# A change to a kernel

A Trainium2 kernel in Tile. Each change is traced through the code before it is run; then its result is given, and at the end why.

## The inputs

From the reference program:

~~~python
D_MODEL = 1024
BATCH = 1
SEQ = 1024
DEPTH = 1
MEM_LEN = 256
N_MLSTM_HEADS = 4
MLSTM_HEAD_DIM = 128
MLSTM_WIDTH = N_MLSTM_HEADS * MLSTM_HEAD_DIM
CONV_WIDTH = 4
MLSTM_CHUNK = 128
N_DIFF_HEADS = 4
DIFF_QK_DIM = 64
DIFF_V_DIM = 2 * DIFF_QK_DIM
DIFF_WIDTH = N_DIFF_HEADS * DIFF_V_DIM
Q_BLOCK = 128
N_MEM_HEADS = 4
MEM_HEAD_DIM = 128
MEM_WIDTH = N_MEM_HEADS * MEM_HEAD_DIM
MIX_WIDTH = MLSTM_WIDTH + DIFF_WIDTH + MEM_WIDTH
IN_WIDTHS = (MLSTM_WIDTH, MLSTM_WIDTH, MLSTM_WIDTH,
             2 * N_DIFF_HEADS * DIFF_QK_DIM, 2 * N_DIFF_HEADS * DIFF_QK_DIM, DIFF_WIDTH, DIFF_WIDTH,
             MEM_WIDTH, MEM_WIDTH)
IN_WIDTH = 4608
NORM_EPS = 1e-6
_first_inputs = first_inputs
_narrow_inputs = first_inputs
CHUNK = 64
LEFT_CHUNKS = 8
BAND = (LEFT_CHUNKS + 1) * CHUNK
ATT_HEADS = 8
ATT_HEAD_DIM = 64
ATT_WIDTH = ATT_HEADS * ATT_HEAD_DIM
MAX_REL_DIST = 128
SGU_CHUNK = 128
SGU_GROUPS = 4
SGU_WIDTH = 512
SGU_GROUP_DIM = SGU_WIDTH // SGU_GROUPS
def setup_inputs(seed=0):
    out = dict(first_inputs(seed))
    for name, value in second_inputs(seed + 1).items():
        if name != "x":
            out[name + "_2"] = value
    for name, value in third_inputs(seed + 2).items():
        if name != "x":
            out[name + "_3"] = value
    return out
def setup_inputs(seed=0):
    import zlib
    import numpy as np
    out = dict(_drawn_inputs(seed))
    spreads = {}
    factors = {}
    for name, (base, spread) in spreads.items():
        noise = np.random.default_rng([zlib.crc32(name.encode()), seed]).standard_normal(out[name].shape)
        drawn = base * np.exp(spread * noise) if base else spread * noise
        out[name] = __import__('jax').numpy.asarray(drawn.astype(out[name].dtype))
    for name, factor in factors.items():
        out[name] = (out[name] * factor).astype(out[name].dtype)
    return out
~~~

## The kernel

This version passes the check below. Parts that the changes do not touch are left out, as marked.

~~~python
from contextlib import ExitStack
import numpy as np
import concourse.bass as bass
import concourse.tile as tile
from concourse import mybir
F32 = mybir.dt.float32
F32R = mybir.dt.float32r
BF = mybir.dt.bfloat16
I32 = mybir.dt.int32
AF = mybir.ActivationFunctionType
OP = mybir.AluOpType
AX = mybir.AxisListType
PSUM = bass.MemoryType.PSUM
DRAM = bass.MemoryType.DRAM
NEG = -1.0e30
EPS = 1e-6
PRIO_E = 300
LEAD = dict(norm_g=1, norm_mix_2=3, norm_ffn_2=3, norm_mix_g_3=3, norm_mlp_g_3=3)
# ... lines 19 to 25 stand in the diff
_VECS = [
    ("norm_g", 8), ("conv_b", 4), ("mnorm_g", 4), ("skip_m", 4), ("dnorm_g", 4), ("mem_norm_g", 8),
    ("final_g", 8), ("conv_w", 16), ("norm_mix_2", 8), ("b_gate_2", 16), ("norm_ffn_2", 8),
    ("norm_final_2", 8), ("norm_mix_g_3", 8), ("lru_conv_w_3", 16), ("lru_conv_b_3", 4),
    ("lru_gate_a_b_3", 4), ("lru_gate_x_b_3", 4), ("lru_a_param_3", 4), ("cc_conv_b_3", 16),
    ("cc_ln_g_3", 4), ("cc_ln_b_3", 4), ("out_norm_lru_g_3", 4), ("out_norm_cc_g_3", 4),
    ("norm_mlp_g_3", 8), ("norm_final_g_3", 8),
]
_VOFF = {}
_o = 0
for _n, _c in _VECS:
    _VOFF[_n] = (_o, _c)
    _o += _c
NV = _o
class Weights:
    def __init__(self, K, ap):
        self.K, self.ap = K, ap
        self.n = ap.shape[0]
        self.loaded = self.split = self.given = 0
        self.raw, self.parts, self.paged = {}, {}, {}
    def load_to(self, i):
        K = self.K
        while self.loaded < min(i, self.n):
            t = self.paged.pop(self.loaded, lambda: K.wr.tile([128, 1024], F32, name="wraw"))()
            K.nc.sync.dma_start(t, self.ap[self.loaded])
            self.raw[self.loaded] = t
            self.loaded += 1
    def split_to(self, i):
        K = self.K
        while self.split < min(i, self.n):
            j = self.split
            self.load_to(j + 1)
            r = self.raw.pop(j)
            s = K.ws.tile([128, 2, 1024], F32R, name="wsplit")
            K.nc.scalar.copy(s[:, 0, :], r)
            K.nc.vector.tensor_sub(s[:, 1, :], r, s[:, 0, :].bitcast(F32))
            self.parts[j] = s
            self.split += 1
            self.load_to(j + 1 + K.wr_bufs)
    def take(self, n):
        j = self.given
        self.load_to(j + 2 * n)
        self.given = self.split = j + n
        return [self.raw.pop(j + i) for i in range(n)]
    def get(self, ahead=1):
        j = self.given
        self.given += 1
        self.split_to(j + 1 + ahead)
        return self.parts.pop(j)
class Kern:
    wr_bufs = 2
    ws_bufs = 4
    pages = 28
    def __init__(self, tc, A):
        self.tc, self.nc, self.A = tc, tc.nc, A
        self.sides = []
    def spawn(self, g):
        self.sides.append(g)
        return g
    def tick(self):
        for s in list(self.sides):
            try:
                next(s)
            except StopIteration:
                self.sides.remove(s)
    def finish(self, *gs):
        while any(g in self.sides for g in gs):
            self.tick()
    def behind(self, *ins):
        es = ExitStack()
        for i in ins:
            es.enter_context(self.tc.issue_after(i.ins))
        return es
    def page(self, shape=(128, 1024), dt=F32, name="pg"):
        return self.pg.tile(list(shape), dt, name=name, tag="pg")
    def xpage(self, shape=(128, 1024), dt=F32, name="px"):
        return self.px.tile(list(shape), dt, name=name, tag="px")
    def split_page(self):
        return self.page((128, 2, 512), F32R, "sp")
    def small(self, shape, dt=F32, name="sm", bufs=None):
# ... lines 106 to 115 left out
                sc = self.sc()
                yield sc[:, :512]
                yield sc[:, 512:]
    def tp(self):
        return self.ps_tp.tile([128, 512], F32, name="tp")
    def mm3(self, ps, w, woff, wn, x, xoff, xn, first, last):
        t = self.nc.tensor
        wh, wl = w[:, 0, woff:woff + wn], w[:, 1, woff:woff + wn]
        xh, xl = x[:, 0, xoff:xoff + xn], x[:, 1, xoff:xoff + xn]
        t.matmul(ps, wh, xh, start=first, stop=False)
        t.matmul(ps, wh, xl, start=False, stop=False)
        t.matmul(ps, wl, xh, start=False, stop=last)
    def split(self, dst, off, n, src, scale=None):
        nc = self.nc
        hi, lo = dst[:, 0, off:off + n], dst[:, 1, off:off + n]
        if scale is None:
            return nc.scalar.copy(hi, src), nc.vector.tensor_sub(lo, src, hi.bitcast(F32))
        return (nc.scalar.activation(hi, src, AF.Copy, scale=scale),
                nc.vector.scalar_tensor_tensor(lo, src, scale, hi.bitcast(F32), op0=OP.mult, op1=OP.subtract))
    def split2(self, dst, off, n, src):
        hi, lo = (d[:, off:off + n] for d in dst)
        self.nc.scalar.copy(hi, src)
        self.nc.vector.tensor_sub(lo, src, hi.bitcast(F32))
    def rsqrt(self, y, v, n, parts=128):
        nc = self.nc
        t = self.nsm.tile([128, 16], F32, name="rsq_t")[:parts, :n]
        nc.vector.tensor_scalar(t.bitcast(I32), v.bitcast(I32), 1, None, op0=OP.logical_shift_right)
        nc.vector.tensor_scalar(y.bitcast(I32), t.bitcast(I32), -1.0, 1597463007.0, op0=OP.mult, op1=OP.add)
        for _ in range(3):
            nc.vector.scalar_tensor_tensor(t, y, -0.5, y, op0=OP.mult, op1=OP.mult)
            nc.vector.tensor_mul(t, t, v)
            nc.vector.scalar_tensor_tensor(y, t, 1.5, y, op0=OP.add, op1=OP.mult)
    def square_sum(self, acc, src, first, scale=1.0, eng=None):
        nc = self.nc
        eng = eng or nc.vector
        if first:
            nc.scalar.activation(acc, src, AF.Square, scale=scale)
        else:
            t = self.half_tmp("sqt")
            nc.scalar.activation(t[:, :acc.shape[-1]], src, AF.Square, scale=scale)
            eng.tensor_add(acc, acc, t[:, :acc.shape[-1]])
    def half_tmp(self, name, dt=F32, bufs=2):
        return self.tmp.tile([128, 512], dt, name=name, tag="half")
    def sums_to_cols(self, ps, off, acc, n):
        for t in range(n):
            self.nc.tensor.matmul(ps[:, off + t:off + t + 1], acc[:, t * 128:(t + 1) * 128], self.ones[:, 0:1],
                                  start=True, stop=True)
    def bcast_cols(self, cols, n):
        ps = self.tp()
        for t in range(n):
            self.row_of(ps[:, t * 128:t * 128 + 128], cols[:, t:t + 1])
        return ps
    def row_of(self, out, col):
        self.nc.tensor.transpose(out, col.to_broadcast([128, 128]), self.ident)
    def gemm_fm(self, n_units, src, evict, halves=(0, 1), N=512, lag=1, gate=None, post=None, wait=None, ahead=True,
                group=0, behind=None):
        ws = []
        if group:
            bank, late = self.banks(), []
            def ends():
                while late:
                    evict(*late.pop(0))
            for h in halves:
                for g in range(0, lag, group):
                    us = range(g, min(g + group, lag))
                    while behind is not None and len(ws) == g and g not in behind:
                        yield
                    while len(ws) < us[-1] + 1:
                        with self.behind(*(behind[g] if behind is not None else ())):
                            ws.append(self.W.get(0))
                    if ahead and h == halves[-1] and us[-1] == lag - 1:
                        self.W.split_to(self.W.given + 1)
                    pss = [next(bank) for _ in us]
                    for k in range(8):
                        while wait is not None and (k, h) not in wait:
                            yield
                        for u in us:
                            self.mm3(pss[u - g], ws[u], k * 128, 128, src(k, h), 0, N, k == 0, k == 7)
                        if k == 7:
                            ends()
                        if k % 2 or len(us) > 2:
                            yield
                    late += [(u, h, pss[u - g]) for u in us]
                    if group > 3 or (h == halves[-1] and us[-1] == lag - 1):
                        with self.tc.high_priority(offset=PRIO_E):
                            ends()
                    yield
                    for u in us if post is not None and h == halves[-1] else ():
                        f = post(u)(u, ws[u])
                        yield
                        f()
            order = []
        else:
            order = [(u, h) for h in halves for u in range(min(lag, n_units))]
            ws = [self.W.get(0) for _ in range(lag)] if lag > 1 else []
        order += [(u, h) for u in range(lag, n_units) for h in halves]
        for i, (u, h) in enumerate(order):
            while gate is not None and not gate(u):
                yield
            if u >= len(ws):
                ws.append(self.W.get())
            elif i == lag + 1 and lag > 1 and ahead:
                self.W.split_to(self.W.given + 1)
            ps = self.mm()
            for k in range(8):
                while wait is not None and (k, h) not in wait:
                    yield
                self.mm3(ps[:, :N], ws[u], k * 128, 128, src(k, h), 0, N, k == 0, k == 7)
                if k == 3 and N == 512:
                    yield
            with self.tc.high_priority(offset=PRIO_E):
                evict(u, h, ps)
            yield
            f = post(u) if post is not None and h == 1 else None
            if f is not None:
                f = f(u, ws[u])
                yield
                f()
    def gemm_tm(self, n_pairs, src, n_tok, evict):
        for u in range(n_pairs):
            w = [self.W.get(), self.W.get()]
            for j in range(n_tok):
                ps = self.mm()
                for k in range(8):
                    x, off = src(k, j)
                    self.mm3(ps[:, :256], x, off, 128, w[k // 4], (k % 4) * 256, 256, k == 0, k == 7)
                with self.tc.high_priority(offset=PRIO_E):
                    evict(u, j, ps[:, :256])
                yield
    def gemm_out(self, src, nk, evict, by_half=False, gate=None):
        if by_half:
            ws = [self.W.get(0) for _ in range(4)]
            order = [(u, m, h) for h in (0, 1) for u in range(4) for m in (0, 1)]
        else:
            ws = []
            order = [(u, m, h) for u in range(4) for m in (0, 1) for h in (0, 1)]
        for i, (u, m, h) in enumerate(order):
            if u >= len(ws):
                ws.append(self.W.get())
            if by_half and i >= 10:
                self.W.split_to(self.W.given + (i - 8) // 2)
            while gate is not None and not gate(h):
                yield
            ps = self.mm()
            for k in range(nk):
                self.mm3(ps, ws[u], k * 256 + m * 128, 128, src(k, h), 0, 512, k == 0, k == nk - 1)
            with self.tc.high_priority(offset=PRIO_E):
                evict(2 * u + m, h, ps)
            yield
    def block_tokens(self, u, xs, gens, B, pages):
        nc = self.nc
        for k in range(4):
            B["B11", k], B["B21", k], B["B22", k] = xs[k, 0], xs[k + 4, 0], xs[k + 4, 1]
        def part(n, k, src):
            t = B[n, k] = pages[n]()
            self.split(t, 0, 512, src)
        for k in range(4):
            nc.vector.tensor_sub(u(k, 0), u(k, 1), u(k, 0))
            nc.gpsimd.tensor_sub(u(k, 1), u(k + 4, 1), u(k, 1))
            part("T1", k, u(k, 0))
            if k % 2:
                yield
        for k in range(4):
            nc.vector.tensor_sub(u(k + 4, 1), u(k + 4, 1), u(k, 0))
            nc.gpsimd.tensor_sub(u(k + 4, 0), u(k + 4, 0), u(k + 4, 1))
            part("T2", k, u(k + 4, 1))
            if k % 2:
# ... lines 283 to 376 left out
    def norm_gen(self, h, u, g, xs, acc, acc2=None, fg=None, r_d=None, lead=1, stay=False):
        nc = self.nc
        n2 = 8 if fg is not None else 4
        for _ in range(lead):
# ... lines 381 to 383 left out
        if fg is not None:
# ... lines 385 to 388 left out
        if fg is not None:
# ... lines 390 to 392 left out
        if fg is not None:
# ... lines 394 to 399 left out
        for k in range(8):
# ... lines 401 to 403 left out
            xs[k, h] = x
# ... lines 405 to 407 left out
        if fg is not None:
# ... lines 409 to 447 left out
    def v(self, name, k=None, n=1):
        o, c = _VOFF[name]
        return self.vec[:, o:o + c] if k is None else self.vec[:, o + k:o + k + n]
# ... lines 451 to 459 left out
        for _ in range(4):
# ... lines 461 to 474 left out
    def block1(self):
# ... lines 476 to 487 left out
        xs = {}
# ... lines 489 to 494 left out
        def x_gen(h):
# ... lines 496 to 503 left out
            yield from self.norm_gen(h, uu, v("norm_g"), xs, acc, lead=LEAD["norm_g"])
# ... lines 505 to 529 left out
        for _ in self.gemm_fm(4, lambda k, h: mview(k), ev_km, halves=(0,), N=256):
# ... lines 531 to 533 left out
        for _ in self.gemm_tm(2, lambda k, j: (mview(k), j * 128), 2, ev_vm):
# ... lines 535 to 545 left out
        src = lambda k, h: xs[k, h]
        for _ in self.gemm_fm(4, src, ev_xm, lag=LAG, wait=xs):
# ... lines 548 to 560 left out
        for _ in self.gemm_tm(2, lambda k, j: (xs[k, j // 4], (j % 4) * 128), 8, ev_om):
            self.tick()
        def ev_z(dst, name):
            def ev(u, h, ps):
# ... lines 565 to 568 left out
            return ev
        for d, n in ((self.szm_d, "szm"), (self.szc_d, "szc"), (self.szd_d, "szd")):
            for _ in self.gemm_fm(4, src, ev_z(d, n)):
# ... lines 572 to 585 left out
        def mem_lane(us):
            for u in us:
# ... lines 588 to 590 left out
        mh = [self.spawn(mem_lane(us)) for us in ((0, 2), (1, 3))]
        for _ in self.gemm_fm(4, src, ev_qc):
# ... lines 593 to 615 left out
        for _ in self.gemm_fm(12, src, ev_d, gate=lambda u: u < 6 or ("odd", u // 3 - 2) in self.have):
# ... lines 617 to 632 left out
        for d in (self.yc_d, self.ym_d):
# ... lines 634 to 636 left out
            if d is self.yc_d:
# ... lines 638 to 649 left out
    def seam(self, u, src, nk, ev_add, fg, g, spill=None, gate=None, stay=False):
        nc, v = self.nc, self.v
        xs = {}
        acc, acc2 = self.page(name="acc"), None
        if fg is not None:
# ... lines 655 to 657 left out
        def ev(m, h, ps):
            ev_add(m, h, ps)
            s = slice(h * 512, h * 512 + 512)
            if spill is not None:
                nc.sync.dma_start(spill[m][:, s], uu(m, h))
            self.square_sum(acc[:, s], uu(m, h), m == 0, eng=nc.gpsimd)
            if fg is not None:
                self.square_sum(acc2[:, s], uu(m, h), m == 0, v(fg, m), eng=nc.gpsimd)
            if m == 7:
                gens.append(self.spawn(self.norm_gen(
                    h, uu, v(g), xs, acc[:, s], acc2[:, s] if fg is not None else None,
                    v(fg) if fg is not None else None, spill[8] if fg is not None else None, LEAD[g], stay)))
        for _ in self.gemm_out(src, nk, ev, by_half=True, gate=gate):
            self.tick()
        return xs, gens
# ... lines 673 to 812 left out
    def mlstm_head(self, h):
# ... lines 814 to 853 left out
        for g in (0, 4):
# ... lines 855 to 876 left out
            for c in range(4):
# ... lines 878 to 881 left out
                if C is None:
# ... lines 883 to 895 left out
            for c in range(4):
                if Cs[c] is None:
# ... lines 898 to 1025 left out
                nc.scalar.copy(od[:, i * 256:i * 256 + 256], acc[:, :256])
                self.p_free += 2
                yield
            self.have.add(("odd", hd))
            self.spawn(self.diff_end(hd, od))
    def diff_end(self, hd, od):
        nc, v = self.nc, self.v
        ps = self.tp()
        for h in (0, 1):
            t = self.half_tmp("osq")
            nc.scalar.activation(t, od[:, h * 512:h * 512 + 512], AF.Square)
            self.sums_to_cols(ps, 4 * h, t, 4)
        r = self.small([128, 16], F32, "dv", 2)
        nc.vector.tensor_scalar(r[:, :8], ps[:, :8], 1.0 / 128, EPS, op0=OP.mult, op1=OP.add)
        self.rsqrt(r[:, 8:], r[:, :8], 8)
        z = [self.half_tmp("zl") for _ in (0, 1)]
        for h in (0, 1):
            nc.sync.dma_start(z[h], self.szd_d[hd][:, h * 512:h * 512 + 512])
        yield
        spill = self.xs_live
        for h in (0, 1):
            bps = self.bcast_cols(r[:, 8 + 4 * h:12 + 4 * h], 4)
            o = od[:, h * 512:h * 512 + 512]
            nc.vector.scalar_tensor_tensor(o, o, v("dnorm_g", hd), bps, op0=OP.mult, op1=OP.mult)
            nc.vector.tensor_mul(o, o, z[h])
            if spill:
                nc.sync.dma_start(self.yd_d[hd][:, h * 512:h * 512 + 512], o)
            else:
                self.yd[hd, h] = self.split_page()
                self.split(self.yd[hd, h], 0, 512, o)
            yield
        if spill:
            self.have.add(("yd_d", hd))
    def gelu2(self, dst, ps):
        nc = self.nc
        nc.scalar.activation(dst, ps, AF.Square, scale=0.044715 ** 0.5)
        nc.vector.scalar_tensor_tensor(dst, dst, 1.0, ps, op0=OP.add, op1=OP.mult)
        nc.scalar.activation(dst, dst, AF.Tanh, scale=(2.0 / np.pi) ** 0.5)
        nc.vector.scalar_tensor_tensor(dst, dst, 1.0, ps, op0=OP.add, op1=OP.mult)
    def block2(self, xs, gens):
        nc, A, tc, v = self.nc, self.A, self.tc, self.v
        D = lambda n, k: self.dr.tile([k, 128, 1024], F32, name=n)
        att_d, ug_d, t_d = D("att_d", 4), D("ug_d", 4), D("t_d", 16)
        vs_d = self.dr.tile([8, 128, 512], F32, name="vs_d")
        nc.vector.tensor_scalar(v("b_gate_2"), v("b_gate_2"), 0.5, None, op0=OP.mult)
        src = lambda k, h: xs[k, h]
        self.have = have = set()
        with ExitStack() as ph:
            e = ph.enter_context
            self.sm = e(tc.tile_pool(name="sm2", bufs=2))
            self.ap = e(tc.tile_pool(name="ap", bufs=2))
            self.bt = e(tc.tile_pool(name="bt", bufs=2))
            self.ptp = e(tc.tile_pool(name="ptp", bufs=8))
            self.pt_free = 8
            kd, qd, vd, bias = {}, {}, {}, {}
            def ev_d(i, h, ps):
                hp, what = divmod(i, 3)
                if what < 2:
                    d = (kd, qd)[what]
                    d[hp, h] = self.split_page()
                    self.split(d[hp, h], 0, 512, ps, None if what == 0 else 0.125)
                else:
                    t = self.half_tmp("vt")
                    nc.scalar.copy(t, ps)
                    tp = self.tp()
                    for j in range(4):
                        nc.tensor.transpose(tp[:, j * 128:(j + 1) * 128], t[:, j * 128:(j + 1) * 128], self.ident)
                    vd[hp, h] = self.split_page()
                    self.split(vd[hp, h], 0, 512, tp)
                    if h == 0:
                        bias[hp] = self.bt.tile([128, 2, 640], F32, name="bias")
                        nc.gpsimd.dma_start(bias[hp], A["bias2"][hp])
                    have.add(("kqv", hp, h))
            def lane(js):
                for hp in range(4):
                    for j in js:
                        while ("kqv", hp, j // 4) not in have:
                            yield
                        yield from self.att_tile(hp, j, qd, kd, vd, bias[hp], att_d)
                        have.add(("att", hp, j))
# ... lines 1106 to 1112 stand in the diff
                t = self.half_tmp("gt")[:, :256]
                self.gelu2(t, ps)
                nc.sync.dma_start(vs_d[j][:, u * 256:u * 256 + 256], t)
            for _ in self.gemm_tm(2, lambda k, j: (xs[k, j // 4], (j % 4) * 128), 8, ev_vs):
                self.tick()
            def ev_u(u, h, ps):
                t = self.half_tmp("gt")
                self.gelu2(t, ps)
                nc.sync.dma_start(ug_d[u][:, h * 512:h * 512 + 512], t)
            for _ in self.gemm_fm(4, src, ev_u):
                self.tick()
            self.finish(*lanes)
        self.px_es = ph = ExitStack()
        self.sm = ph.enter_context(tc.tile_pool(name="sm2b", side="right", bufs=1))
        self.px = ph.enter_context(tc.tile_pool(name="px2", side="right", bufs=8))
        ys = {}, {}
        raw = {}
        sg = self.spawn(self.sgu_gen(vs_d, ug_d, ys[1], raw))
        rl = self.spawn(self.att_reload(att_d, ys[0]))
        def ev_gate(u, h, ps):
            t = self.half_tmp("gl")
            nc.scalar.activation(t, ps, AF.Tanh, scale=0.5, bias=v("b_gate_2", u))
            nc.sync.dma_start(t_d[u][:, h * 512:h * 512 + 512], t)
        for _ in self.gemm_fm(16, src, ev_gate):
            self.tick()
        self.finish(sg, rl)
        for h in (0, 1):
            for k in (2, 3):
                ys[1][k, h] = self.split_page()
                self.split(ys[1][k, h], 0, 512, raw[k][:, h * 512:h * 512 + 512])
        u2 = []
        mg = {}
        uu = lambda k, h: u2[k][:, h * 512:h * 512 + 512]
        def ev_add(m, h, ps):
            nc.vector.scalar_tensor_tensor(uu(m, h), ps, 0.5, uu(m, h), op0=OP.mult, op1=OP.add)
        part = {}
        def br(m0):
            for m in (m0, m0 + 1):
                for h in (0, 1):
                    for b in (0, 1):
                        t = self.half_tmp("gl")
                        nc.gpsimd.dma_start(t, t_d[8 * b + m][:, h * 512:h * 512 + 512])
                        ps = self.mm()
                        for k in range(4):
                            self.mm3(ps, part[b], k * 256 + (m - m0) * 128, 128, ys[b][k, h], 0, 512, k == 0, k == 3)
                        nc.vector.scalar_tensor_tensor(t, t, 1.0, ps, op0=OP.add, op1=OP.mult)
                        if b == 0:
                            t0 = t
                        yield
                    nc.vector.tensor_add(t0, t0, t)
                    mg[m % 4, h] = self.split_page()
                    self.split(mg[m % 4, h], 0, 512, t0)
        ru = self.spawn(self.residual(u2, self.x1_d, v("final_g"), self.xpage, "u2"))
        for grp in (0, 1):
            for m0 in (4 * grp, 4 * grp + 2):
                part[0], part[1] = self.W.get(), self.W.get()
                for _ in br(m0):
                    self.tick()
            if grp == 0:
                self.finish(ru)
                m4 = dict(mg)
                for _ in self.gemm_out(lambda k, h: m4[k, h], 4, ev_add):
                    self.tick()
        u2_d, hid_d = D("u2_d", 8), D("hid2_d", 22)
        xs, gens = self.seam(u2, lambda k, h: mg[k, h], 4, ev_add, None, "norm_ffn_2", u2_d, stay=True)
        def store(m, h, t):
            nc.sync.dma_start(hid_d[m][:, h * 512:h * 512 + 512], t)
        B = {}
        px = ExitStack()
        extra = px.enter_context(tc.tile_pool(name="px2x", side="right", bufs=3))
        def page(shape=(128, 1024), name="pg"):
            pool = extra if name == "wraw2" or (name == "ssum" and not B.get("s")) else self.px
            B["s"] = name == "ssum" or B.get("s")
            return pool.tile(list(shape), F32, name=name, tag="px")
        for i in range(20):
            self.W.paged[self.W.given + 5 + 2 * i] = lambda: page(name="wraw2")
        at = {}
        def ev_up(i, h, ps):
            m, what = divmod(i, 2)
            if what == 0:
                at[m, h] = self.half_tmp("silu")
                self.silu2(at[m, h], ps)
            else:
                t = at[m, h]
                nc.vector.tensor_mul(t, t, ps)
                store(m, h, t)
        def out(i, block, t, ps):
            if block in ("C11", "C12"):
                z = self.half_tmp("silu")
                nc.scalar.activation(z, t, AF.Tanh, scale=0.5)
                nc.vector.scalar_tensor_tensor(t, z, 1.0, t, op0=OP.add, op1=OP.mult)
            elif block == "C22":
                nc.vector.tensor_mul(t, t, ps)
                store(2 + i, 1, t)
            else:
                nc.vector.tensor_mul(t, t, ps)
                store(2 + i, 0, t)
        self.block_up(uu, xs, gens, B, dict.fromkeys(("T1", "T2", "T3", "T4"), self.split_page), ev_up)
        for _ in self.block_gemm(20, B, page, out):
            self.tick()
        px.close()
        hid = {}
        self.down = 0
        dl = self.spawn(self.down_loads(u2, u2_d, (self.xpage, self.page), hid, hid_d, FF_GROUPS))
        m0 = 0
        for gi, n in enumerate(FF_GROUPS):
            src3 = lambda k, h, m0=m0: hid[m0 + k, h]
            self.down = gi
            while (m0 + n - 1, 1) not in hid:
                self.tick()
            if gi + 1 < len(FF_GROUPS):
                if gi + 2 == len(FF_GROUPS):
                    mg = self.spawn(self.meta_norm())
                for _ in self.gemm_out(src3, n, ev_add):
                    self.tick()
            else:
                self.finish(mg, dl)
                self.x2_d = self.dr.tile([9, 128, 1024], F32, name="x2_d")
                r = self.seam(u2, src3, n, ev_add, "norm_final_2", "norm_mix_g_3", self.x2_d)
            m0 += n
        return u2, r
    def block_up(self, u, xs, gens, B, pages, ev):
        def blocks():
            while any(g in self.sides for g in gens):
# ... lines 1237 to 1243 stand in the diff
        nc = self.nc
        t0 = max(0, j - 4)
        nt = j + 1 - t0
        n = 128 * nt
        while self.pt_free < nt:
            yield
        self.pt_free -= nt
        o = 512 - 128 * (4 - t0) if j >= 4 else 0
        segs = [(max(t0, 4 * b), min(j + 1, 4 * b + 4)) for b in (0, 1) if max(t0, 4 * b) < min(j + 1, 4 * b + 4)]
        p = self.ap.tile([128, 2, 640], F32, name="p")
        st = self.small([128, 8], F32, "ast")
        qt = qd[hp, j // 4]
        qs = slice((j % 4) * 128, (j % 4) * 128 + 128)
        pss = [self.sc(), self.sc()]
        for a, b in segs:
            w = slice(o + (a - t0) * 128, o + (b - t0) * 128)
            ks = slice((a % 4) * 128, (a % 4) * 128 + (b - a) * 128)
            kt = kd[hp, a // 4]
            for i, (x, y) in enumerate(((0, 0), (0, 1), (1, 0))):
                for hd in (0, 1):
                    P = slice(64 * hd, 64 * hd + 64)
                    nc.tensor.matmul(pss[hd][:, w], qt[P, x, qs], kt[P, y, ks], start=i == 0, stop=i == 2)
        for hd in (0, 1):
            ps = pss[hd]
            nc.vector.tensor_tensor_reduce(p[:, hd, :n], ps[:, o:o + n], bias[:, hd, 640 - n:], 1.0, -3.0e38,
                                           OP.add, OP.max, st[:, hd:hd + 1])
            nc.vector.tensor_scalar(st[:, 2 + hd:3 + hd], st[:, hd:hd + 1], -1.0, None, op0=OP.mult)
            nc.scalar.activation(p[:, hd, :n], p[:, hd, :n], AF.Exp, bias=st[:, 2 + hd:3 + hd],
                                 accum_out=st[:, 4 + hd:5 + hd])
        nc.vector.reciprocal(st[:, 6:8], st[:, 4:6])
        for hd in (0, 1):
            nc.vector.tensor_scalar(p[:, hd, :n], p[:, hd, :n], st[:, 6 + hd:7 + hd], None, op0=OP.mult)
        yield
        yield
        pts = []
        for b in range(0, nt, 2):
            tp = self.tp()
            w = min(2, nt - b)
            for i in range(w):
                for hd in (0, 1):
                    nc.tensor.transpose(tp[:, i * 256 + hd * 128:i * 256 + hd * 128 + 128],
                                        p[:, hd, (b + i) * 128:(b + i) * 128 + 128], self.ident)
            for i in range(w):
                t = self.ptp.tile([128, 2, 256], F32R, name="pt")
                self.split(t, 0, 256, tp[:, i * 256:i * 256 + 256])
                pts.append(t)
            yield
        tp = self.tp()
        for i in range(nt):
            kt = t0 + i
            self.mm3(tp[:, :256], vd[hp, kt // 4], (kt % 4) * 128, 128, pts[i], 0, 256, i == 0, i == nt - 1)
        t = self.small([128, 128], F32, "ao")
        for hd in (0, 1):
            P = slice(64 * hd, 64 * hd + 64)
            nc.scalar.copy(t[P, :], tp[P, hd * 128:hd * 128 + 128])
        nc.sync.dma_start(att_d[hp][:, j * 128:j * 128 + 128], t)
        self.pt_free += nt
        yield
    def att_reload(self, d, y):
        for k in range(4):
            for h in (0, 1):
                t = self.half_tmp("rl")
                self.nc.gpsimd.dma_start(t, d[k][:, h * 512:h * 512 + 512])
                yield
                y[k, h] = self.split_page()
                self.split(y[k, h], 0, 512, t)
                yield
    def sgu_gen(self, vs_d, ug_d, ys, raw):
        nc, A = self.nc, self.A
        wt = self.xpage((128, 4, 128), name="sguw")
        nc.gpsimd.dma_start(wt, A["sguw"])
        nc.gpsimd.affine_select(wt, wt, pattern=[[0, 4], [1, 128]], compare_op=OP.is_ge, fill=0.0, base=0,
                                channel_multiplier=-1)
        gb = self.xpage((128, 2, 512), name="sgugb")
        bs = self.xpage((128, 4, 128), name="sgubs")
        for t, n in ((gb[:, 0, :], "sgug"), (gb[:, 1, :], "sgub"), (bs, "sgubs")):
            a = A[n]
            nc.gpsimd.dma_start(t, bass.AP(tensor=a.tensor, offset=a.offset, ap=[[0, 128]] + [[1, 512]])
                                if n != "sgubs" else bass.AP(tensor=a.tensor, offset=a.offset,
                                                             ap=[[0, 128], [128, 4], [1, 128]]))
# ... lines 1324 to 1394 left out
    def block3(self, u2, xs, gens):
        nc, A, tc, v = self.nc, self.A, self.tc, self.v
        self.have = have = set()
        src = lambda k, h: xs[k, h]
# ... lines 1399 to 1413 left out
        self.log1p(q[:, 4:8], q[:, 0:4], q[:, 8:12], q[:, 12:16])
        nc.vector.tensor_scalar(q[:, 0:4], ap, -1.0, 0.0, op0=OP.mult, op1=OP.max)
        nc.vector.tensor_add(q[:, 0:4], q[:, 0:4], q[:, 4:8])
        nc.vector.tensor_scalar(sp[:, 0:4], q[:, 0:4], 4.0, None, op0=OP.mult)
        nc.vector.tensor_scalar(sp[:, 4:8], q[:, 0:4], -4.0, None, op0=OP.mult)
        self.sp3 = sp
        self.lrug = self.small([128, 2, 4, 128], F32, "lrug")
        nc.gpsimd.dma_start(self.lrug, A["lrug"])
        self.cm = self.small([128, 4, 4, 8], F32, "cm")
        nc.vector.memset(self.cm, 0.0)
        self.lm = self.small([128, 4, 16], F32, "lm")
        vmt = self.small([128, 4, 16], F32, "vmt")
        gl_d = self.dr.tile([4, 128, 1024], F32, name="gl_d")
        c_d = self.dr.tile([4, 128, 4, 264], F32, name="c_d")
        vt, self.ct, self.xl, self.xc = {}, {}, {}, {}
        yl = []
        def meta(u, w):
            what, m = units[u]
            ps = self.mm()
            for k in range(8):
                nc.tensor.matmul(ps[:, :256], self.mz[:, k, :], w[:, :, k * 128:k * 128 + 128],
                                 start=k == 0, stop=k == 7)
            t = self.half_tmp("mS")
            nc.scalar.copy(t[:48, :256], ps[:48, :256])
            def fin():
                tp = self.tp()
                nc.tensor.matmul(tp[:, :16], t[:48, :128], sel, start=True, stop=False)
                nc.tensor.matmul(tp[:, :16], t[:16, 128:256], self.ident[:16, :16], start=False, stop=True)
                if what == "v":
                    nc.vector.tensor_copy(vmt[:, m, :], tp[:, :16])
                elif what == "g":
                    z = self.nsm.tile([128, 16], F32, name="zz")
                    nc.scalar.activation(z, tp[:, :16], AF.Tanh, scale=0.5)
                    ph = lambda t: t.rearrange("p (a q) -> p q a", q=4)
                    nc.vector.scalar_tensor_tensor(self.cm[:, m, :, 4:8], ph(z), 1.0, ph(vmt[:, m, :]),
                                                   op0=OP.add, op1=OP.mult)
                    nc.sync.dma_start(c_d[m][:, :, 0:8], self.cm[:, m])
                    for q in range(4):
                        nc.sync.dma_start(self.ct[m][32 * q:32 * q + 32],
                                          c_d[m][:, q, :].rearrange("(g c) t -> c g t", g=4))
                else:
                    nc.vector.tensor_copy(self.lm[:, m, :], tp[:, :16])
                have.add(("meta", what, m))
            return fin
        units = UNITS_3
        def ev(u, h, ps):
            what, m = units[u]
            s = slice(h * 512, h * 512 + 512)
            if what == "v":
                vt[m, h] = self.half_tmp("vt3")
                nc.scalar.copy(vt[m, h], ps)
            elif what == "g":
                t = self.half_tmp("g3")
                nc.scalar.activation(t, ps, AF.Tanh, scale=0.5)
                if h == 0:
                    self.ct[m] = (c0 if m == 0 else self.px).tile([128, 4, 264], F32, name="ct", tag="px")
                c = self.half_tmp("cq").rearrange("p (q t) -> p q t", q=4)
                ph = lambda t: t.rearrange("p (t q) -> p q t", q=4)
                nc.vector.scalar_tensor_tensor(c, ph(t), 1.0, ph(vt[m, h]), op0=OP.add, op1=OP.mult)
                nc.sync.dma_start(c_d[m][:, :, 8 + h * 128:136 + h * 128], c)
                have.add(("ct", m, h))
            elif what == "x":
                if h == 0:
                    self.xl[m] = self.page(name="xl")
                nc.scalar.copy(self.xl[m][:, s], ps)
                have.add(("xl", m, h))
            else:
                t = self.half_tmp("g3")
                self.gelu2(t, ps)
                if len(yl) > m:
                    self.lru_gate(yl[m], m, h, t)
                else:
                    nc.sync.dma_start(gl_d[m][:, s], t)
                    have.add(("gl", m, h))
                have.add(("l", m, h))
        self.ys = {}
        self.hl, self.co = {}, {}
        self.conv_taps(0)
        self.spawn(self.conv_in())
        cg = [self.spawn(self.conv_gen(h)) for h in (0, 1)]
# ... lines 1494 to 1500 stand in the diff
        px = ExitStack()
        self.px = px.enter_context(tc.tile_pool(name="px3", side="right", bufs=7))
        have.add("px3")
        u0, u3 = LAG_3, []
        for i, q in enumerate(SEQ_3):
            n = len(" ".join(SEQ_3[:i + 1]).split()) - u0
            for _ in self.gemm_fm(n, src, lambda u, h, ps: ev(u + u0, h, ps),
                                  post=lambda u: (lambda j, w: meta(j + u0, w)) if units[u + u0][0] != "l" else None):
                self.tick()
            u0 += n
            if u0 == len(units) and self.xs_live:
                self.xs_live = False
                ru = self.spawn(self.residual(u3, self.x2_d, v("norm_final_2"), self.page, "u3"))
            for _ in self.conv_pair((2 * i, 2 * i + 1)):
                self.tick()
        uu = lambda k, h: u3[k][:, h * 512:h * 512 + 512]
        def ev_add(m, h, ps):
            nc.vector.tensor_add(uu(m, h), uu(m, h), ps)
        self.finish(ru)
        for _ in self.gemm_out(lambda k, h: self.ys[k, h], 4, ev_add, True, lambda h: (3, h) in self.ys):
            self.tick()
        u3_d = self.dr.tile([8, 128, 1024], F32, name="u3_d")
        hid_d = self.dr.tile([32, 128, 1024], F32, name="hid3_d")
        xs, gens = self.seam(u3, lambda k, h: self.ys[4 + k, h], 4, ev_add, None, "norm_mlp_g_3", u3_d,
                             lambda h: (7, h) in self.ys, True)
        self.finish(*cg)
        px.close()
        es.close()
        px = ExitStack()
        self.px = px.enter_context(tc.tile_pool(name="px4", side="right", bufs=11))
        def store(m, h, t):
            nc.sync.dma_start(hid_d[m][:, h * 512:h * 512 + 512], t)
        for i in range(14):
            self.W.paged[self.W.given + 5 + 2 * i] = lambda i=i: (self.page if i else self.xpage)(name="wraw2")
        def relu2(m, h, t, x):
            nc.vector.scalar_tensor_tensor(t, x, 0.0, x, op0=OP.max, op1=OP.mult)
            store(m, h, t)
        def ev_up(i, h, ps):
            t = self.half_tmp("hd")
            nc.scalar.activation(t, ps, AF.Relu)
            nc.vector.tensor_mul(t, t, t)
            store(i, h, t)
        def out(i, block, t, ps):
            if block == "C21":
                t = self.half_tmp("hd")
                nc.scalar.activation(t, ps, AF.Relu)
                nc.vector.tensor_mul(t, t, t)
                store(4 + 2 * i + 1, 0, t)
            else:
                relu2(4 + 2 * i + (block == "C22"), block != "C11", t, t)
        B, hid = {}, {}
        xsp = lambda: self.xpage((128, 2, 512), F32R, "sp")
        self.block_up(uu, xs, gens, B, dict(T1=self.split_page, T2=xsp, T3=xsp, T4=self.split_page), ev_up)
        first = [self.xpage, self.xpage]
        def page(shape=(128, 1024), name="pg"):
            return (first.pop() if first else self.page)(shape, F32, name)
        for _ in self.block_gemm(14, B, page, out):
            self.tick()
        self.down = 0
        self.spawn(self.down_loads(u3, u3_d, (self.page, self.xpage), hid, hid_d, (4,) * 8))
        for gi in range(8):
            m0 = 4 * gi
            src3 = lambda k, h, m0=m0: hid[m0 + k, h]
            self.down = gi
            while (m0 + 3, 1) not in hid:
                self.tick()
            if gi < 7:
                for _ in self.gemm_out(src3, 4, ev_add):
                    self.tick()
            else:
                self.final(u3, src3)
        px.close()
    def final(self, u3, src):
        nc, v = self.nc, self.v
        ws = [self.W.get(0) for _ in range(4)]
        gens = []
        for o, n in FINAL:
            acc = self.page((128, n), name="acc")
            h, off = divmod(o, 512)
            for m in range(8):
                ps = self.mm()
                for k in range(4):
                    self.mm3(ps[:, :n], ws[m // 2], k * 256 + m % 2 * 128, 128, src(k, h), off, n, k == 0, k == 3)
# ... lines 1584 to 1611 left out
    def conv_in(self):
        for m in range(4):
            while not {("meta", "g", m), "px3"} <= self.have:
# ... lines 1615 to 1755 left out
    def conv4(self, out, x, hist, n, m):
# ... lines 1757 to 1762 left out
        for s in (1, 2, 3):
            nc.vector.scalar_tensor_tensor(out[:, s:], x[:, :n - s], w(s), out[:, s:], op0=OP.mult, op1=OP.add)
            if hist is not None:
                nc.vector.scalar_tensor_tensor(out[:, :s], hist[:, 16 - s:], w(s), out[:, :s], op0=OP.mult, op1=OP.add)
    def lru_gen(self, ys):
        nc, v = self.nc, self.v
        ma, mb, mx, mt = (self.small([128, 4, 16], F32, n) for n in ("lma", "lmb", "lmx", "lmt"))
        for m in range(4):
            while ("meta", "x", m) not in self.have or ("xl", m, 1) not in self.have:
# ... lines 1772 to 1814 left out
    def run(self):
        tc, nc, A = self.tc, self.nc, self.A
        with ExitStack() as es:
# ... lines 1818 to 1829 left out
            with ExitStack() as ph:
                self.sm = ph.enter_context(tc.tile_pool(name="sm1", bufs=1))
                self.consts()
                u, (xs, gens) = self.block1()
            u, (xs, gens) = self.block2(xs, gens)
            self.block3(u, xs, gens)
# ... lines 1836 to 1949 left out
~~~

## The check

Each version is built for the chip and then run in the instruction-level simulator with its race detector on. The run must end, and the outputs must be finite and agree with the reference within bounds. A version can fail by a data race, a semaphore race, a deadlock, NaN or inf, wrong values, a read of memory that it has not written, or a refusal by the build. The simulator fills memory that was never written with NaN and refuses most reads of bytes that still belong to an earlier tile. Tile gives a tile its slot at its first write; tiles of one tag take their slots in the order in which the code first writes them, while other ready work may be reordered; a deadlock over slots is found when the kernel is built.

## Change 1, to the kernel above

~~~diff
--- before.py
+++ after.py
@@ -19,7 +19,7 @@
 LEAD_F = 2
 FINAL = (0, 512), (512, 256), (768, 256)
 FF_GROUPS = (2, 4, 4, 4, 4, 4)
-LAG = 3
+LAG = 4
 LAG_3 = 4
 SEQ_3 = ["v0 g0 x0 v1 g1 x1 v2", "g2 x2 v3 g3 x3 l0 l1 l2 l3"]
 UNITS_3 = [(c[0], int(c[1])) for q in SEQ_3 for c in q.split()]
@@ -1106,7 +1106,7 @@
             lanes = [self.spawn(lane(js)) for js in ((0, 3, 4, 7), (1, 2, 5, 6))]
             done = lambda hp: all(("att", hp, j) in have for j in range(8))
             for _ in self.gemm_fm(12, src, ev_d, lag=LAG, gate=lambda u: u < 6 or done(u // 3 - 2),
-                                  wait=xs, group=LAG):
+                                  wait=xs, group=2):
                 self.tick()
             self.finish(*gens)
             def ev_vs(u, j, ps):
@@ -1237,7 +1237,7 @@
                 yield
             yield from self.block_tokens(u, xs, gens, B, pages)
         tg = self.spawn(blocks())
-        for _ in self.gemm_fm(4, lambda k, h: xs[k, h], ev, lag=4, wait=xs, ahead=False, group=4):
+        for _ in self.gemm_fm(4, lambda k, h: xs[k, h], ev, lag=4, wait=xs, ahead=False, group=2):
             self.tick()
         self.finish(tg, *gens)
     def att_tile(self, hp, j, qd, kd, vd, bias, att_d):
@@ -1494,7 +1494,7 @@
         self.lacc = self.page((128, 2, 512), name="lacc")
         self.spawn(self.lru_gen(yl))
         lg = self.spawn(self.lru_out(gl_d, yl))
-        for _ in self.gemm_fm(LAG_3, src, ev, lag=LAG_3, post=lambda u: meta, wait=xs, group=LAG_3):
+        for _ in self.gemm_fm(LAG_3, src, ev, lag=LAG_3, post=lambda u: meta, wait=xs, group=2):
             self.tick()
         self.finish(*gens)
         self.px_es.close()
~~~

### Trace

1. The hunks, in order.
 - `LAG = 3` becomes 4. It reaches `gemm_fm(4, src, ev_xm, lag=LAG, wait=xs)` in block1 and the 12-unit `gemm_fm` in block2: "wsplit" slots, order of evictions.
 - Block2's `group=LAG` becomes `group=2`: PSUM banks drawn in pairs, `late` evictions, `ev_d` pages, start of the attention lanes.
 - `block_up`: group 4 to 2, so weights 2 and 3 are taken later and evictions become late ones.
 - Block3: group 4 to 2, also moving the `meta` posts.

2. Weight slots in the grouped path. With lag=4, `ws` holds four "wsplit" tiles over both halves, and `ws_bufs = 4`. Does the fifth split close a cycle? `split_to(self.W.given + 1)` now fires at h=1, g=2, after the h=1, g=0 matmuls, and in block3 after the posts that read ws[0] and ws[1]. The readers of ws[0] are thus already written.

3. Block1, ungrouped. The order is (0,0),(1,0),(2,0),(3,0),(0,1),(1,1),(2,1),(3,1). At i=5 `elif i == lag + 1` splits a fifth tile; ws[0] was last read at i=4. `ev_xm` and the page users there are left out; four h=0 results now precede the first h=1 result instead of three. No page total can be formed.

4. Units after the group in block2. `order` starts at u=4; `W.get()` appends 4, 5, ... 11. At i=5, u=6 and len(ws)=7, so the `elif` asks for a split that `get` has already made. Indices and weight order agree.

5. Banks. `late` is emptied at k == 7 of the next group, so two groups of two, four banks, are live; formerly six in block2. The head of `banks` is left out; the printed end yields both halves of an sc tile. Reading it as two mm banks and then sc halves, h0/g0 takes mm, h0/g2 one sc, h1/g0 the other sc, h1/g2 mm again. The mm pair was evicted at k == 7 of h0/g2. No half of one group shares a tile with another group.

6. Lanes starting inside the group. Unit 2 h=0 is evicted at k == 7 of h1/g0, so `("kqv", 0, 0)` appears before h1/g2. `att_tile` then asks `pss = [self.sc(), self.sc()]`, while one sc may still hold h1/g0. Can that hang? The second score tile waits for the eviction of units 0 and 1, h=1. That eviction does only `self.split` into split pages; it uses no tp, no half tile and nothing from attention. Other ready work may pass the blocked matmul, so it runs. The later unit 2 h=1 needs tp behind the lane's tp, and the lane needs nothing from unit 2 h=1 for j=0 to 3.

7. Pages in block2. kd[0,0] and qd[0,0] may now be written before all of xs[*,1]. Sixteen xs pages, two of these, two acc pages and at most eight u pages make 28, against `pages = 28`; whether u sits in this pool is left out. Units 2 and 3 follow the full xs, since h1/g0 waits on (7, 1).

8. Block3's posts. Post 1 writes `self.ct[m]`: who defines it? `ev` for g0, h=0 runs at k == 7 of h0/g2, before h1 posts. vmt from v0 is written before g0's `fin`. `meta` takes `self.mm()` with h1/g0 still unevicted; by step 5 that group sits on sc, so the mm slots are free and "mS" does not queue behind its own dependency. Half tiles: at v0/g0, h=1 the live ones are vt[1,0], vt[0,1], g3 and cq, as under the old order. "px3" enters `have` only after the group, when ct h=1 is written.

9. `block_up`. SiLU pairs (0,1) and (2,3) stay within a group. Fetching weight 3 still loads raw index 5 through `paged`. In block3 the px demand is 1 raw + 8 T pages + 2 `first` = 11 of 11, whatever their order.

10. Values and PSUM flags. Each bank's accumulation keeps `k == 0` as start and `k == 7` as end. As the Trainium skill says, a start clears written bits over a whole bank, and each unit owns a bank, so interleaved units do not disturb each other.

11. Forecast: no certain fault. The riskiest access is a lane's sc tile taken while h1/g0 is unevicted; `self.split(d[hp, h], 0, 512, ps, ...)`, independent of the lane, closes it. Page pressure in block1 and block2 leaves a residual chance of a slot deadlock.

Verdict before the run: it passes the check (chance of passing: 70 in 100).

### Result

The version produced NaN or inf.

~~~text
NonfiniteError: c_d_18259 has 16384 nan elements, 48.484848484848484%
~~~

## Trying a fix

The message names `c_d` with 16384 NaN elements, 48.48 percent. That fits one read `c_d[m][:, q, :]` of 128 x 264 = 33792 elements in which 128 x 128 were never written. In block3 `g0` is unit 1. With `group=2`, its h=1 result enters `late` after h1/g0, and `ends()` runs only at k == 7 of h1/g2. The posts of units 0 and 1 come between, so `fin` copies `c_d[0]` into `self.ct[0]` before `ev` stores columns 136 to 263. Formerly `group > 3` evicted before any post; the change to `group=2` removed that. A repair can evict a last-half group before its posts. The condition in `gemm_fm` is the right place, since it keeps the pairs and covers every grouped call with posts; block3's is the only one printed.

~~~diff
--- before.py
+++ after.py
@@ -197,5 +197,5 @@
                             yield
                     late += [(u, h, pss[u - g]) for u in us]
-                    if group > 3 or (h == halves[-1] and us[-1] == lag - 1):
+                    if group > 3 or (h == halves[-1] and (post is not None or us[-1] == lag - 1)):
                         with self.tc.high_priority(offset=PRIO_E):
                             ends()
~~~

At h1/g0 the results of `v0` and `g0` are now evicted before either post, so all 264 columns of `c_d[0]` are stored before `fin` reads them. The order of evictions stays the old one, and posts 0 and 1 merely precede the h=1 evictions of `x0` and `v1`. Half tiles gain no extra long-lived holder, and banks are freed sooner. A later fault in block3, not reached by the failed run, is the remaining risk. Chance of passing: 88 in 100.

The patched version passed the check.

The pass confirms that evicting units 0 and 1 of h=1 before their posts removes the NaN; the patched version was not run on a chip. It cures the fault and gives up only the deferral of that one eviction past the posts; the pairs of banks and `LAG = 4` stay. Moving the loads of `self.ct[m]` out of `fin` until both halves are stored would be another place to mend.

## Why change 1 failed

The rule comes from the code: `fin` for a `g` unit loads whole rows, so both halves must be stored earlier in the program. Before the change, one group held all four units, so in the last half both terms of the condition, `group > 3` and `us[-1] == lag - 1`, were true, and `ends()` ran before the posts. With `group=2` neither holds for units 0 and 1.

A chip would be harmed (not run): Tile keeps the dependences of program order, so the load comes before the store and takes whatever that DRAM held into `self.ct[0]`.

The trace in hindsight. Step 8 went wrong. It asked who defines `self.ct[m]` and checked `vmt`, then closed with ""px3" enters `have` only after the group, when ct h=1 is written". That assumes the consumer is the gated `conv_in`. The earlier reader is `fin` itself, with no gate on `("ct", m, 1)`. The step had noted that `meta` runs with "h1/g0 still unevicted", but used this only for banks and did not ask what that eviction was to store.

Listing the three writers of `c_d[m]`, columns 0:8, 8:136 and 136:264, against that read would have shown the gap.

Step 11's "no certain fault" falls with step 8.

To carry over. When a regrouping defers evictions past a per-unit post callback, list every range the callback reads, DRAM included, and check that each one's eviction is written before the callback in program order.
